# A change to a kernel

A Trainium2 kernel in Tile. Each change is traced through the code before it is run; then its result is given, and at the end why.

## The inputs

From the reference program:

~~~python
D_MODEL = 1024
BATCH = 1
SEQ = 128
DEPTH = 2
DEC_BATCH = 1
DEC_SEQ = 512
PAST_LEN = 128
GRID_W = 64
W_A = D_MODEL // 2
N_POOL_GROUPS = 4
POOL_GROUP = W_A // N_POOL_GROUPS
POOL_HALF = (1, 2, 4, 8)
N_HEADS_B = 8
HEAD_DIM_B = (D_MODEL // 2) // N_HEADS_B
W_B = N_HEADS_B * HEAD_DIM_B
WIN_H = 8
WIN_W = 16
W_C = D_MODEL // 2
W_D = D_MODEL // 2
CONV_C = 3
CONV_D = 31
N_EVEN = (DEPTH + 1) // 2
N_ODD = DEPTH // 2
IN_EVEN = 2 * W_A + 4 * W_B
IN_ODD = 4 * W_C + 3 * W_D
EPS = 1e-6
kernel_name = "hybrid_pool_natten_conv_dit_step"
_drawn_inputs = setup_inputs
def setup_inputs(seed: int = 0) -> dict:
    key = jax.random.key(seed)
    ks = jax.random.split(key, 24)
    nrm = lambda k, s: jax.random.normal(k, s, jnp.float32)
    D = D_MODEL
    return {
        "x_prompt": nrm(ks[0], (BATCH, SEQ, D)),
        "x_sample": nrm(ks[1], (DEC_BATCH, DEC_SEQ, D)),
        "cache_k": nrm(ks[2], (DEC_BATCH, N_EVEN, N_HEADS_B, PAST_LEN, HEAD_DIM_B)),
        "cache_v": nrm(ks[3], (DEC_BATCH, N_EVEN, N_HEADS_B, PAST_LEN, HEAD_DIM_B)),
        "c": nrm(ks[4], (DEC_BATCH, D)),
        "c_ctx": nrm(ks[5], (D,)),
        "norm_g": 1.0 + 0.02 * nrm(ks[6], (DEPTH, D)),
        "w_mod": 0.5 * D ** -0.5 * nrm(ks[7], (DEPTH, D, 3 * D)),
        "b_mod": 0.02 * nrm(ks[8], (DEPTH, 3 * D)),
        "w_in_even": D ** -0.5 * nrm(ks[9], (N_EVEN, D, IN_EVEN)),
        "w_pool": POOL_GROUP ** -0.5 * nrm(ks[10], (N_EVEN, N_POOL_GROUPS, POOL_GROUP, POOL_GROUP)),
        "pool_scale": 1.0 + 0.1 * nrm(ks[11], (N_EVEN, W_A)),
        "rpb": 0.1 * nrm(ks[12], (N_EVEN, N_HEADS_B, 2 * WIN_H - 1, 2 * WIN_W - 1)),
        "w_out_even": (W_A + W_B) ** -0.5 * nrm(ks[13], (N_EVEN, W_A + W_B, D)),
        "w_in_odd": D ** -0.5 * nrm(ks[14], (N_ODD, D, IN_ODD)),
        "conv_c": CONV_C ** -0.5 * nrm(ks[15], (N_ODD, CONV_C, W_C)),
        "conv_d": CONV_D ** -0.5 * nrm(ks[16], (N_ODD, CONV_D, W_D)),
        "conv_d_b": 0.02 * nrm(ks[17], (N_ODD, W_D)),
        "ln_g": 1.0 + 0.02 * nrm(ks[18], (N_ODD, W_D)),
        "ln_b": 0.02 * nrm(ks[19], (N_ODD, W_D)),
        "w_out_odd": (W_C + W_D) ** -0.5 * nrm(ks[20], (N_ODD, W_C + W_D, D)),
        "final_g": 1.0 + 0.02 * nrm(ks[21], (D,)),
    }
def setup_inputs(seed=0):
    import zlib
    import numpy as np
    out = dict(_drawn_inputs(seed))
    spreads = {}
    factors = {'cache_k': 6.021,
     'cache_v': 5.076,
     'norm_g': 2.86,
     'pool_scale': 3.759,
     'rpb': 64.0,
     'conv_d_b': 26.039,
     'ln_g': 64.0,
     'ln_b': 64.0,
     'final_g': 7.36}
    for name, (base, spread) in spreads.items():
        noise = np.random.default_rng([zlib.crc32(name.encode()), seed]).standard_normal(out[name].shape)
        drawn = base * np.exp(spread * noise) if base else spread * noise
        out[name] = __import__('jax').numpy.asarray(drawn.astype(out[name].dtype))
    for name, factor in factors.items():
        out[name] = (out[name] * factor).astype(out[name].dtype)
    return out
~~~

## The kernel

This version passes the check below. Parts that the changes do not touch are left out, as marked.

~~~python
from contextlib import ExitStack
from functools import partial
import numpy as np
import concourse.bacc as bacc
import concourse.bass as bass
import concourse.tile as tile
from concourse import mybir
from concourse.bass_utils import run_bass_kernel_spmd
from concourse.masks import make_identity
F32 = mybir.dt.float32
F32R = mybir.dt.float32r
BF16 = mybir.dt.bfloat16
AF = mybir.ActivationFunctionType
ALU = mybir.AluOpType
ET = mybir.EngineType
AX = mybir.AxisListType
P = 128
D = 1024
NK = 8
TP = 128
TS = 512
T = TP + TS
H0 = 384
PB = 128
HALVES = ((0, H0), (H0, T))
AHEAD = 2
FILL_P, FILL_V, FILL_O, FILL_A = (2, 1, 1, 1, 1, 1, 0, 1, 0), (2, 2, 2, 2), (1, 1), 8
GW = 64
ROWS = 8
NH = 8
HD = 64
EPS = 1e-6
NEG = -1e30
RB = 15 * 31
RBW = 576
STEPS = ((1, 2, 1), (1, 2, 1), (1, 2, 1), (1, 2, 1)) + ((1, 2, 1), (1, 2, 1), (1, 2, 1), (1, 1, 1)) * 2
STEPS += ((1, 1, 0), (1, 2, 0), (1, 1, 0), (1, 1, 1))
PADC = 15
TG = TP + PADC + TS + 1
UPAD = 8
SMALL = [
    ("norm_g", 2 * NK), ("b_mod", 2 * 3 * NK), ("pool_scale", 4), ("conv_c", 4 * 3),
    ("conv_d", 4 * 31), ("conv_d_b", 4), ("ln_g", 4), ("ln_b", 4), ("final_g", NK), ("mask_i", 32), ("mask_e", 2),
]
OFF = {}
_o = 0
for _n, _s in SMALL:
    OFF[_n] = (_o, _o + _s)
    _o += _s
NSMALL = _o
def build(nc, tc, ctx, a):
    V, S, G, PE = nc.vector, nc.scalar, nc.gpsimd, nc.tensor
    PS = bass.MemoryType.PSUM
    const = ctx.enter_context(tc.tile_pool(name="const", bufs=1))
    hpool = ctx.enter_context(tc.tile_pool(name="hpool", bufs=1))
    opool = ctx.enter_context(tc.tile_pool(name="opool", bufs=16))
    wpool = ctx.enter_context(tc.tile_pool(name="wpool", bufs=4))
    cond = const.tile([P, 2 * NK], F32, name="cond")
    small = const.tile([P, NSMALL], F32, name="small")
    def sm(name):
        lo, hi = OFF[name]
        return small[:, lo:hi]
    def view(t, off, dims):
        return bass.AP(tensor=t.tensor, offset=t.offset + off, ap=[list(t.ap[0])] + [list(d) for d in dims])
    def two(t, n):
        return t.rearrange("p (a b) -> p a b", b=n)
    conds = const.tile([P, NK, 32], F32, name="conds")
    G.memset(conds, 0.0)
    eps = const.tile([P, 1], F32, name="eps")
    G.memset(eps, EPS)
    eps2 = const.tile([P, 1], F32, name="eps2")
    ones = const.tile([P, P], F32, name="ones")
    G.memset(ones, 1.0 / D)
    warm = ones.bitcast(BF16)
    sel = const.tile([P, 4, P], F32, name="sel")
    G.memset(sel, 0.0)
    for g in range(4):
        G.memset(sel[32 * g:32 * g + 1, g, :], 1.0)
    ident = const.tile([P, P], F32, name="ident")
    make_identity(nc, ident)
    fold = const.tile([P, 4], F32, name="fold")
    G.tensor_tensor(view(fold, 0, [[2, 2], [1, 2]]), view(ident, 0, [[32, 2], [1, 2]]), view(ident, 64, [[32, 2], [1, 2]]),
                    op=ALU.add)
    mod = [const.tile([P, 3, NK, 2], F32, name=f"mod{l}") for l in range(2)]
    hs = [const.tile([P, NK, 2], F32, name=f"hs{l}") for l in range(2)]
    h_hi = [hpool.tile([P, T], F32R, name=f"h_hi{k}") for k in range(NK)]
    h_lo = [hpool.tile([P, T], F32R, name=f"h_lo{k}") for k in range(NK)]
    def behind(op, prev):
        tc.add_manual_dep(op.ins, prev.ins.name,
                          mybir.DependencyInfo(mybir.DependencyClass.NoSync, mybir.DependencyReason.DATA), reason="order")
    pins = []
    roots = []
    def split(hi, lo, src):
        op = S.copy(hi, src)
        for prev in pins:
            behind(op, prev)
        V.tensor_tensor(lo, src, hi.bitcast(F32), op=ALU.subtract)
    def dma_w(src, eng=S):
        raw = wpool.tile([P, D], F32, name="w_raw", bufs=2)
        eng.dma_start(raw, src)
        return raw
    def split_w(raw):
        hi = wpool.tile([P, D], F32R, name="w_hi")
        lo = wpool.tile([P, D], F32R, name="w_lo")
        split(hi, lo, raw)
        return hi, lo
    order = [a["w_in_even"][m] for m in (4, 0, 5, 1, 6, 2, 7, 3)]
    order += [a["w_v"][:, k * D:(k + 1) * D] for k in range(4)]
    order += [a["w_in_even"][m + i] for i in range(4) for m in (8, 12)] + [a["w_in_even"][23]]
    order += [a["w_out_even"][m] for m in range(NK)]
    order += [a["w_in_odd"][m] for m in (20, 16, 21, 17, 22, 18, 23, 19)]
    order += [a["w_in_odd"][m + i] for i in range(4) for m in (4, 8, 12, 0)]
    order += [a["w_in_odd"][m] for m in range(24, 28)]
    order += [a["w_out_odd"][m] for m in range(NK)]
    ready, live, pre = [], [], []
    def prefetch():
        while order and len(pre) < 2:
            pre.append(dma_w(order.pop(0), nc.sync))
    def ahead():
        while (order or pre) and len(live) + len(ready) < 4 and len(ready) < AHEAD:
            ready.append(split_w(pre.pop(0) if pre else dma_w(order.pop(0))))
    def next_w(free=0, more=True):
        del live[:free]
        ahead()
        live.append(ready.pop(0))
        if more:
            ahead()
        return live[-1]
    def ahead_behind(op):
        pins.append(op)
        ahead()
        pins.clear()
    def mm_k(ps, w, x_hi, x_lo, k, first, last, hs_=(0, 1)):
        hi, lo = w
        ks = slice(k * P, (k + 1) * P)
        trips = ((hi, x_hi), (hi, x_lo), (lo, x_hi))
        for i, (ww, xx) in enumerate(trips):
            for hf in hs_:
                t0, t1 = HALVES[hf]
                PE.matmul(ps[:, PB + t0:PB + t1], ww[:, ks], xx[k][:, t0:t1],
                          start=(first and i == 0), stop=(last and i == 2))
    def mtile(pool, x_hi, x_lo, more=True):
        w = next_w(len(live), more)
        ps = pool.tile([P, 1024], F32, name="mm")
        for k in range(NK):
            mm_k(ps, w, x_hi, x_lo, k, k == 0, k == NK - 1)
        return ps
    def full(ps):
        return ps[:, PB:PB + T]
    def ps_sample(ps):
        return view(ps, PB, [[384, 2], [1, 256]])
    def ps_prompt(ps):
        return ps[:, PB + 256:PB + 384]
    def tok_sample(t):
        return view(t, 0, [[384, 2], [1, 256]])
    SEGS = ((0, slice(256, 384)), (1, None))
    def seg_view(t, seg):
        return tok_sample(t) if seg is None else t[:, seg]
    def stat_add(stat, acc, n, on, first, last):
        w = n // 4
        for g in range(4):
            PE.matmul(stat[32 * g:32 * g + 32, 0:w], on[:, 0:32], acc[:, g * w:(g + 1) * w], start=first, stop=last,
                      tile_position=(0, 32 * g))
    def rsqrt_bcast(stat, rs, bc, n, scale=1.0):
        w = n // 4
        roots.append(S.activation(rs[:, 0:w], stat[:, 0:w], AF.Sqrt, bias=eps, scale=scale))
        op = V.reciprocal(rs[:, 0:w], rs[:, 0:w])
        for g in range(4):
            PE.matmul(bc(g, w), sel[:, g, :], rs[:, 0:w], start=True, stop=True)
        return op
    bm = [sm("b_mod").rearrange("p (l j k) -> p l j k", l=2, j=3)[:, l] for l in range(2)]
    ng = [sm("norm_g").rearrange("p (l k) -> p l k", l=2)[:, l] for l in range(2)]
    def mod_scale(l, k0, n):
        V.scalar_tensor_tensor(hs[l][:, k0:k0 + n, :], mod[l][:, 1, k0:k0 + n, :], 1.0,
                               ng[l][:, k0:k0 + n].unsqueeze(2).broadcast_to([P, n, 2]), op0=ALU.add, op1=ALU.mult)
    def make_h(l, k, xr, tmp):
        h = tmp.tile([P, T], F32, name="h32")
        for c, seg in SEGS:
            S.activation(seg_view(h, seg), seg_view(xr, seg), AF.Identity, bias=mod[l][:, 0, k, c:c + 1],
                         scale=hs[l][:, k, c:c + 1])
        S.copy(h_hi[k], h)
        return h
    w_in = a["w_in_even"]
    gb = [None] * 4
    ga = [None] * 4
    def silu_gb(ps, name):
        t = opool.tile([P, T], F32, name=name, tag="o")
        S.activation(t, full(ps), AF.Silu)
        return t
    def natural(t, mh):
        return view(t, 32 * mh, [[8, 4], [GW, 8], [1, 8]])
    def grouped(ps, mh):
        return view(ps, PB + 384 * mh, [[64, 4], [8, 8], [1, 8]])
    def silu_ga(ps, name):
        t = opool.tile([P, T], F32, name=name, tag="o")
        for mh in range(2):
            S.activation(natural(t, mh), grouped(ps, mh), AF.Silu)
        S.activation(t[:, TS:T], ps_prompt(ps), AF.Silu)
        return t
    modc = ExitStack()
    modp = modc.enter_context(tc.tile_pool(name="modp", bufs=2, side="right"))
    condb = modp.tile([P, 2, D], F32, name="condb", bufs=1)
    junk = modp.tile([P, D], BF16, name="junk", bufs=1)
    wts = []
    by_hand = []
    todo = [(0, 2, d) for d in range(NK)] + [(1, j, d) for j in (1, 0, 2) for d in range(NK)]
    done = {}
    def dma_wt():
        if len(wts) < len(todo):
            wt = modp.tile([P, D], F32, name="wt")
            nc.sync.dma_start(wt, a["w_modT"][todo[len(wts)]])
            wts.append(wt)
    def fill_mod(n):
        for _ in range(min(n, len(todo))):
            dma_wt()
            l, j, d = todo.pop(0)
            wt = wts.pop(0)
            for c in range(2):
                op = V.scalar_tensor_tensor(junk, wt, 1.0, condb[:, c, :], op0=ALU.mult, op1=ALU.mult,
                                            accum_out=mod[l][:, j, d, c:c + 1])
                if not by_hand:
                    tc.keep_in_program_order(op)
            if d == NK - 1:
                m = mod[l][:, j]
                V.tensor_tensor(m, m, bm[l][:, j].unsqueeze(2).broadcast_to([P, NK, 2]), op=ALU.add)
                if j == 1:
                    mod_scale(l, 0, NK)
    pmm = ctx.enter_context(tc.tile_pool(name="pmm", bufs=2, space=PS))
    with ExitStack() as st:
        sp = st.enter_context(tc.tile_pool(name="start", bufs=1))
        tmp = st.enter_context(tc.tile_pool(name="starttmp", bufs=2))
        pp = st.enter_context(tc.tile_pool(name="startps", bufs=1, space=PS))
        st.enter_context(tc.manual_schedule(engines={ET.PE, ET.Activation, ET.DVE, ET.SP}))
        wm_f = a["w_mod"]
        def load_mod(d, n=2):
            for j in range(n):
                t = tmp.tile([P, NK, P], F32, name="wm", bufs=11)
                nc.sync.dma_start(t.rearrange("p k n -> p (k n)"), wm_f[len(wms) % 2, d])
                wms.append(t)
        wms = []
        nc.sync.dma_start(cond, a["cond"])
        xk = [opool.tile([P, T], F32, name=f"x{k}", tag="o") for k in range(NK)]
# ... lines 243 to 249 left out
        def macc():
            return pp.tile([P, 512], F32, name="modacc", bufs=1)
        mtr = pp.tile([P, 512], F32, name="modtr", bufs=1)
        bc = pp.tile([P, 1024], F32, name="mm")
        def keep_warm(n):
            for _ in range(n):
                PE.matmul(bc[:, 0:256], warm[:, 0:P], warm, start=True, stop=True)
# ... lines 257 to 259 left out
        for k in range(NK):
            sq = tmp.tile([P, T], F32, name="sq", bufs=3)
# ... lines 262 to 265 left out
        rs = sp.tile([P, T // 4], F32, name="rs")
        r0 = opool.tile([P, T], F32, name="r0", tag="o")
# ... lines 268 to 271 left out
        def mod_rows(d):
            acc = macc()
            for k in range(NK):
                for j in range(2):
                    g = 2 * (k % 2) + j
                    PE.matmul(acc[32 * g:32 * g + 32, 0:P], conds[:, k, :], wms[2 * d + j][:, k, :],
                              start=(k < 2), stop=(k >= NK - 2), tile_position=(0, 32 * g))
            rows = tmp.tile([P, P], F32, name="mod_rows")
            V.tensor_copy(rows, acc[:, 0:P])
            return rows
        def mod_fin(d, rows):
            PE.matmul(mtr[:, 384:388], rows, fold, start=True, stop=True)
            V.tensor_tensor(mod[0][:, 0:2, d, :], two(mtr[:, 384:388], 2),
                            bm[0][:, 0:2, d].unsqueeze(2).broadcast_to([P, 2, 2]), op=ALU.add)
            mod_scale(0, d, 1)
        def xr(k):
            V.tensor_tensor(two(xk[k], 320), two(xk[k], 320), bc2 if k < 2 else two(r0, 320), op=ALU.mult)
        h32 = {}
        def hk(k):
            h32[k] = make_h(0, k, xk[k], tmp)
        def lo(k):
            V.tensor_tensor(h_lo[k], h32[k], h_hi[k].bitcast(F32), op=ALU.subtract)
        def warm_up(n):
            for _ in range(n):
                PE.matmul(mtr[:, 160:288], warm[:, 0:P], warm[:, 0:P], start=True, stop=True)
        rows = mod_rows(0)
        for g in range(4):
            PE.matmul(bc[:, (g // 2) * 512 + (g % 2) * 160:(g // 2) * 512 + (g % 2 + 1) * 160], sel[:, g, :], rs,
                      start=True, stop=True)
        mod_fin(0, rows)
        xr(0)
        first = [split_w(raws[0])]
        load_mod(2, 1)
        raws.append(dma_w(w_in[22], nc.sync))
        load_mod(2, 1)
        load_mod(3)
        load_mod(4)
        fps = [pmm.tile([P, 1024], F32, name="mm") for _ in range(2)]
        def mains(k, ts=(0, 1, 2)):
            for i in ts:
                mm_k(fps[i], first[i], h_hi, h_lo, k, k == 0, k == NK - 1)
        warm_up(12)
        rows = mod_rows(1)
        load_mod(5)
        xr(1)
        hk(0)
        lo(0)
        warm_up(12)
        mod_fin(1, rows)
        first.append(split_w(raws[1]))
        mains(0, (0,))
        hk(1)
        lo(1)
        warm_up(6)
        mains(0, (1,))
        S.copy(two(r0, 320), bc2)
        fps.append(pp.tile([P, 1024], F32, name="mm"))
        rows = mod_rows(2)
        mains(1, (0,))
        mod_fin(2, rows)
        xr(2)
        first.append(split_w(raws[2]))
        load_mod(6)
        hk(2)
        mains(1, (1,))
        rows = mod_rows(3)
        load_mod(7)
        cb = a["condb"]
        nc.sync.dma_start(condb, bass.AP(tensor=cb.tensor, offset=cb.offset, ap=[[0, P], [1, 2 * D]]))
        dma_wt()
        raws.append(dma_w(order.pop(0), nc.sync))
        xr(3)
        lo(2)
        mains(0, (2,))
        mod_fin(3, rows)
        hk(3)
        xr(4)
        mains(1, (2,))
        for k in range(2, NK):
            if k < NK - 2:
                rows = mod_rows(k + 2)
            if k < NK - 1:
                lo(k + 1)
            if k == NK - 2:
                ready.append(split_w(raws[3]))
            mains(k, (0,))
            if k < NK - 2:
                mod_fin(k + 2, rows)
                hk(k + 2)
            if k == 4:
                S.activation(condb, condb, AF.Silu)
            if k < NK - 3:
                xr(k + 3)
            mains(k, (1, 2))
        for i in range(3):
            gb[i] = silu_gb(fps[i], f"gb{i}")
    attc = ExitStack()
    att = attc.enter_context(tc.tile_pool(name="att", bufs=2))
    ctxv = att.tile([P, 512], F32, name="ctxv", bufs=1)
    vt = att.tile([P, 5, 512], F32, name="vt", bufs=1)
    NB = 2
    bias = [att.tile([P, 1280], F32, name=f"bias{j}", bufs=1) for j in range(NB)]
    mps = ExitStack()
    ps_s = mps.enter_context(tc.tile_pool(name="ps_s", bufs=2, space=PS))
    ps_t = mps.enter_context(tc.tile_pool(name="ps_t", bufs=1, space=PS))
    ps_o = mps.enter_context(tc.tile_pool(name="ps_o", bufs=1, space=PS))
    mixc = ExitStack()
    mix = mixc.enter_context(tc.tile_pool(name="mix", bufs=2))
    rf = a["rpb"]
    for j in range(NB):
        G.memset(bias[j][:, 0:128], 0.0)
        G.memset(bias[j][:, 384:512], 0.0)
        G.memset(view(bias[j], 640, [[384, 2], [1, 128]]), 0.0)
    raw_b = []
    def load_raw(i, rows=range(8)):
        if rows[0] == 0:
            raw_b[:] = [att.tile([P, 2, 256], F32, name="raw_b", bufs=1)]
        t = raw_b[0]
        for r in rows:
            for m in range(2):
                p0 = 64 * m + 8 * r
                nc.sync.dma_start(t[p0:p0 + 8], bass.AP(
                    tensor=rf.tensor, offset=rf.offset + 2 * i * RBW + 31 * r + 8 * m + 24,
                    ap=[[1, 8], [RBW, 2], [1, 256]]))
    bs = [[t[:, 128:512], t[:, 512:896], t[:, 0:384], t[:, 896:1280]] for t in bias]
    def bias_inner(j):
        t = bias[j]
        ab = t[:, 128:384]
        G.tensor_tensor(view(ab, 0, [[64, 4], [8, 8], [1, 8]]), view(raw_b[0][:, j, :], 248, [[-8, 4], [-31, 8], [-1, 8]]),
                        view(sm("mask_i"), 0, [[8, 4], [0, 8], [1, 8]]), op=ALU.add)
        G.tensor_copy(view(t, 512, [[256, 2], [1, 128]]), two(ab, 128))
    def bias_edge(j):
        for s in range(2):
            G.tensor_scalar(view(bias[j], 896 + 256 * s, [[64, 2], [8, 8], [1, 8]]),
                            view(raw_b[0][:, j, :], 240, [[-8, 2], [-31, 8], [-1, 8]]), sm("mask_e")[:, s:s + 1], None,
                            op0=ALU.add)
    UW = UPAD + TS + UPAD + TP + UPAD
    U0, U1 = UPAD, UPAD + TS + UPAD
    wp = mix.tile([P, 4, P], F32, name="wp", bufs=1)
    nc.sync.dma_start(wp, a["w_pool"])
    def pool_mixer(g):
        half = (1, 2, 4, 8)[g]
        u = mix.tile([P, UW], F32, name="u", bufs=1)
        inv = mix.tile([P, T], F32, name="inv", bufs=1)
        iv = a["inv"][g]
        nc.sync.dma_start(inv, bass.AP(tensor=iv.tensor, offset=iv.offset, ap=[[0, P], [1, T]]))
        for z in (slice(0, U0), slice(U0 + TS, U1), slice(U1 + TP, UW)):
            G.memset(u[:, z], 0.0)
        ps = mtile(pmm, h_hi, h_lo, False)
        for mh in range(2):
            S.copy(natural(u[:, U0:U0 + TS], mh), grouped(ps, mh))
        op = S.copy(u[:, U1:U1 + TP], ps_prompt(ps))
        ahead_behind(op)
        cur, w = u, 1
        while w < 2 * half:
            nx = mix.tile([P, UW], F32, name="ub", bufs=2)
            V.tensor_tensor(nx[:, 0:UW - 2 * w + 1], cur[:, 0:UW - 2 * w + 1], cur[:, w:UW - w + 1], op=ALU.add)
            cur, w = nx, 2 * w
        p = mix.tile([P, T], F32, name="pp")
        for j, (c, seg) in enumerate(SEGS):
            o, n = ((U1, TP), (U0, TS))[j]
            pv, ivv = seg_view(p, seg), seg_view(inv, seg)
            wsum, uu = cur[:, o - half:o - half + n], u[:, o:o + n]
            if seg is None:
                wsum, uu = two(wsum, 256), two(uu, 256)
            V.tensor_tensor(pv, wsum, ivv, op=ALU.mult)
            V.tensor_tensor(pv, pv, uu, op=ALU.subtract)
        return p
    def pool_out(g, p):
        ps = pmm.tile([P, 1024], F32, name="mm")
        for t0, t1 in HALVES:
            PE.matmul(ps[:, PB + t0:PB + t1], wp[:, g, :], p[:, t0:t1], start=True, stop=True)
        ao = mix.tile([P, T], F32, name="ao", bufs=1)
        sc = sm("pool_scale")[:, g:g + 1]
        V.scalar_tensor_tensor(tok_sample(ao), ps_sample(ps), sc, two(ga[g][:, 0:TS], 256), op0=ALU.mult, op1=ALU.mult)
        V.scalar_tensor_tensor(ao[:, 256:384], ps_prompt(ps), sc, ga[g][:, TS:T], op0=ALU.mult, op1=ALU.mult)
        hi = opool.tile([P, T], F32R, name="o_hi", tag="o")
        lo = opool.tile([P, T], F32R, name="o_lo", tag="o")
        split(hi, lo, ao)
        o_hi[g], o_lo[g] = hi, lo
    o_hi = [None] * NK
    o_lo = [None] * NK
    fill_mod(FILL_P[0])
    pend = None
    for g in range(4):
        ga[g] = silu_ga(mtile(pmm, h_hi, h_lo), f"ga{g}")
        fill_mod(FILL_P[1 + 2 * g])
        p = pool_mixer(g)
        if pend:
            pool_out(*pend)
        pend = (g, p)
        if g == 1:
            load_raw(0)
        fill_mod(FILL_P[2 + 2 * g])
    vps = [ps_s.tile([P, 512], F32, name="ps_s") for _ in range(2)]
    vps += [ps_t.tile([P, 512], F32, name="ps_t"), ps_o.tile([P, 512], F32, name="ps_o")]
    vps.append(pmm.tile([P, 1024], F32, name="mm")[:, 0:512])
    vsl = [slice(0, 128), slice(128, 256), slice(384, 512), slice(512, 640), slice(256, 384)]
    for k2 in range(4):
        fill_mod(FILL_V[k2])
        hi, lo = next_w(len(live))
        for k in (2 * k2, 2 * k2 + 1):
            whi, wlo = (t[:, (k % 2) * 512:(k % 2) * 512 + 512] for t in (hi, lo))
            for c in range(5):
                for n, (xx, ww) in enumerate(((h_hi, whi), (h_hi, wlo), (h_lo, whi))):
                    PE.matmul(vps[c], xx[k][:, vsl[c]], ww, start=(k == 0 and n == 0), stop=(k == NK - 1 and n == 2))
        if k2 == 1:
            pool_out(*pend)
    for c in range(5):
        S.copy(vt[:, c, :], vps[c])
    nc.sync.dma_start(a["out_v"], vt[:, 4, :])
    nc.sync.dma_start(ctxv, a["cache_v"])
    mixc.close()
    atc = ExitStack()
    atp = atc.enter_context(tc.tile_pool(name="atp", bufs=2))
    HR = (slice(0, 64), slice(64, 128))
    st_ = [{} for _ in range(4)]
    kl = atp.tile([P, 2, T], F32R, name="kl", bufs=1)
    for hh in range(2):
        G.memset(kl[HR[1 - hh], hh, :].bitcast(F32), 0.0)
    def ctx_in(i):
        cs = atp.tile([P, 2, P], F32, name="ctxk", bufs=1)
        nc.sync.dma_start(cs, a["cache_k"][:, i])
        st_[i]["cs"] = cs
    low, credit = [], [-1.0, -6.0]
    def spend(act, dve):
        credit[0] -= act
        credit[1] -= dve
    def later(act, dve, fn, tag=None, front=False):
        low.insert(0 if front else len(low), (act, dve, fn, tag))
    def emit_low(n):
        act, dve, fn, _ = low.pop(n)
        spend(act, dve)
        fn()
    def force(tag):
        last = max([n for n, it in enumerate(low) if it[3] == tag], default=-1)
        for _ in range(last + 1):
            emit_low(0)
    def drain(us):
        for n in range(2):
            credit[n] = min(credit[n] + us, 1.0)
        while True:
            if not low and spare[0] > 0 and todo:
                spare[0] -= 1
                fill_later()
            if not low or credit[0 if low[0][0] else 1] <= 0:
                return
            emit_low(0)
    spare = [FILL_A]
    def fill_later():
        dma_wt()
        l, j, d = todo.pop(0)
        wt = wts.pop(0)
        def half(c):
            V.scalar_tensor_tensor(junk, wt, 1.0, condb[:, c, :], op0=ALU.mult, op1=ALU.mult,
                                   accum_out=mod[l][:, j, d, c:c + 1])
        def end():
            m = mod[l][:, j]
            V.tensor_tensor(m, m, bm[l][:, j].unsqueeze(2).broadcast_to([P, NK, 2]), op=ALU.add)
            if j == 1:
                mod_scale(l, 0, NK)
        for c in range(2):
            later(0, 1.26, partial(half, c))
        if d == NK - 1:
            later(0, 0.25, end)
    def split_later(hi, lo, src, tag, cost):
        later(cost[0], 0, lambda: S.copy(hi, src), tag)
        later(0, cost[1], lambda: V.tensor_tensor(lo, src, hi.bitcast(F32), op=ALU.subtract), tag)
    def next_w_later(free):
        del live[:free]
        force("w%d" % id(ready[0][0]))
        live.append(ready.pop(0))
        while (order or pre) and len(live) + len(ready) < 4 and len(ready) < AHEAD:
            raw = pre.pop(0) if pre else dma_w(order.pop(0), nc.sync)
            hi = wpool.tile([P, D], F32R, name="w_hi")
            lo = wpool.tile([P, D], F32R, name="w_lo")
            ready.append((hi, lo))
            tag = "w%d" % id(hi)
            split_later(hi, lo, raw, tag, (0.95, 1.14))
            later(0, 0.01, prefetch, tag)
        return live[-1]
    def k_in(i, ps):
        kh = atp.tile([P, 2, T], F32R, name="kh")
        k32 = atp.tile([P, TP], F32, name="k32", bufs=1)
        cs = st_[i]["cs"]
        def high(hh):
            hr, ot = HR[hh], HR[1 - hh]
            S.copy(tok_sample(kh[hr, hh, :]), ps_sample(ps[hr]))
            nc.sync.dma_start(tok_sample(kh[ot, hh, :]).bitcast(F32), tok_sample(kh[hr, hh, :]).bitcast(F32))
        def rest():
            S.copy(kh[:, :, 256:384], cs)
            S.copy(k32, ps_prompt(ps))
            nc.sync.dma_start(a["out_k"][i], k32)
        for hh in range(2):
            later(0.5, 0, partial(high, hh), "kh%d" % i)
        later(0.55, 0, rest, "kh%d" % i)
        st_[i].update(kh=kh, kps=ps, k32=k32)
    def k_lo(i):
        kh, ps, cs = (st_[i][n] for n in ("kh", "kps", "cs"))
        def low_part(hh):
            hr = HR[hh]
            V.tensor_tensor(tok_sample(kl[hr, hh, :]), ps_sample(ps[hr]), tok_sample(kh[hr, hh, :]).bitcast(F32),
                            op=ALU.subtract)
            V.tensor_tensor(kl[hr, hh, 256:384], cs[hr, hh], kh[hr, hh, 256:384].bitcast(F32), op=ALU.subtract)
        force("kh%d" % i)
        for hh in (1, 0):
            later(0, 0.85, partial(low_part, hh), "kl%d" % i, True)
    def q_in(i, ps, m):
        qq = atp.tile([P, 2, TS], F32R, name="qq")
        q32 = atp.tile([P, TP], F32, name="q32")
        pieces = [(hh, slice(o, o + 2 * n), view(ps[HR[hh]], PB + off, [[step, 2], [1, n]]), n)
                  for hh in range(2) for o, off, step, n in ((0, 64, 320, 192), (384, 0, 576, 64))]
        def high(hh, qs, src, n):
            S.activation(two(qq[HR[hh], hh, qs], n), src, AF.Copy, scale=0.125)
        def low_part(hh, qs, src, n):
            V.scalar_tensor_tensor(two(qq[HR[1 - hh], hh, qs], n), src, 0.125, two(qq[HR[hh], hh, qs].bitcast(F32), n),
                                   op0=ALU.mult, op1=ALU.subtract)
        for p in pieces:
            later(0.4 if p[3] > 64 else 0.2, 0, partial(high, *p), m)
        later(0.2, 0, lambda: S.activation(q32, ps_prompt(ps), AF.Copy, scale=0.125), m)
        for p in pieces:
            later(0, 0.47 if p[3] > 64 else 0.2, partial(low_part, *p), m)
        st_[i].update(qq=qq, q32=q32, pts={}, sns={})
    def scores(i, b):
        c = st_[i]
        sps = [ps_s.tile([P, 512], F32, name="ps_s") for _ in range(2)]
        for hh in range(2):
            qv = c["qq"][:, hh, 128 * b:128 * b + 128]
            for n, kk in enumerate((c["kh"], kl)):
                km = kk[:, hh, 128 * b:128 * b + 384] if b < 3 else view(kk[:, hh, :], 0, [[256, 3], [1, 128]])
                PE.matmul(sps[hh][:, 0:384], qv, km, start=(n == 0), stop=(n == 1))
        sns = []
        for hh in range(2):
            sn = atp.tile([P, 384], F32, name="sn", bufs=4)
            mx = atp.tile([P, 1], F32, name="mx", bufs=4)
            V.tensor_tensor_reduce(out=sn, in0=sps[hh][:, 0:384], in1=bs[hh][b], scale=-1.0, scalar=3e38,
                                   op0=ALU.add, op1=ALU.min, accum_out=mx)
            sume = atp.tile([P, 1], F32, name="sume", bufs=4)
            S.activation(sn, sn, AF.Exp, bias=mx, scale=-1.0, accum_out=sume)
            sns.append([sn, sume])
        spend(1.2, 0.96)
        c["sns"][b] = sns
    def norm(i, b):
        for it in st_[i]["sns"][b]:
            rc = atp.tile([P, 1], F32, name="rc", bufs=4)
            dg = atp.tile([P, P], F32, name="dg")
            V.reciprocal(rc, it[1])
            V.tensor_scalar(dg, ident, rc, None, op0=ALU.mult)
            it[1] = dg
        spend(0, 0.5)
    def prompt_scores(i):
        c = st_[i]
        mx = atp.tile([P, 2], F32, name="mx2")
        sume = atp.tile([P, 2], F32, name="sume2")
        sn = atp.tile([P, 256], F32, name="snp", tag="snp", bufs=1)
        s2 = two(sn, P)
        spp = [pool.tile([P, 512], F32, name=pool.name) for pool in (ps_s, ps_t)]
        for hh in range(2):
            PE.matmul(spp[hh][:, 0:P], c["q32"][HR[hh]], c["k32"][HR[hh]], start=True, stop=True)
            V.tensor_reduce(mx[:, hh:hh + 1], spp[hh][:, 0:P], axis=AX.X, op=ALU.max)
        V.tensor_scalar(mx, mx, -1.0, None, op0=ALU.mult)
        for hh in range(2):
            S.activation(s2[:, hh, :], spp[hh][:, 0:P], AF.Exp, bias=mx[:, hh:hh + 1], scale=1.0,
                         accum_out=sume[:, hh:hh + 1])
        rc = atp.tile([P, 2], F32, name="rc2")
        def scale():
            V.reciprocal(rc, sume)
            V.tensor_tensor(s2, s2, rc.unsqueeze(2).broadcast_to([P, 2, P]), op=ALU.mult)
        spend(0.8, 0.7)
        later(0, 0.4, scale, "snp%d" % i, True)
        c["snp"] = sn
    def flip(pool, sn, n, name="pt", dg=ident):
        tps = pool.tile([P, 512], F32, name=pool.name)
        for k in range(n):
            PE.matmul(tps[:, k * P:(k + 1) * P], sn[:, k * P:(k + 1) * P], dg, start=True, stop=True)
        pt = atp.tile([P, n * P], F32, name=name, tag="pt" if n == 3 else "snp", bufs=2 if n == 3 else 1)
        S.copy(pt, tps[:, 0:n * P])
        return pt
    def values(i, b):
        c = st_[i]
        if b == 0:
            c["po"] = ps_o.tile([P, 512], F32, name="ps_o")
        keys = ((0, 1, -1), (1, -1, 2), (-1, 2, 3), (0, -1, 3))[b]
        for n, k in enumerate(keys):
            for hh in range(2):
                h = 2 * i + hh
                vv = (ctxv if k < 0 else vt[:, k, :])[:, h * HD:(h + 1) * HD]
                PE.matmul(c["po"][HR[hh], b * P:(b + 1) * P], vv, c["pts"][b][hh][:, n * P:(n + 1) * P],
                          start=(n == 0), stop=(n == 2))
    def values_prompt(i):
        c = st_[i]
        pop = ps_s.tile([P, 512], F32, name="ps_s")
        for hh in range(2):
            h = 2 * i + hh
            PE.matmul(pop[HR[hh], 0:P], vt[:, 4, h * HD:(h + 1) * HD], c["ptp"][:, hh * P:(hh + 1) * P], start=True,
                      stop=True)
        popc = atp.tile([P, P], F32, name="popc", bufs=1)
        S.copy(popc, pop[:, 0:P])
        c["popc"] = popc
    def gate_b(i):
        c = st_[i]
        po = c["po"]
        bo = atp.tile([P, T], F32, name="bo", bufs=1)
        def half(rh):
            r0_ = 32 * rh
            for m0 in (1, 4):
                V.tensor_tensor(view(bo, 384 * rh + 8 * m0, [[8, 3], [GW, 4], [1, 8]]),
                                view(po, 64 * (m0 - 1) + r0_, [[64, 3], [8, 4], [1, 8]]),
                                view(gb[i], 64 * m0 + (128 if m0 > 3 else 0) + r0_, [[64, 3], [8, 4], [1, 8]]), op=ALU.mult)
            V.tensor_tensor(view(bo, 384 * rh, [[56, 2], [GW, 4], [1, 8]]),
                            view(po, 384 + r0_, [[64, 2], [8, 4], [1, 8]]),
                            view(gb[i], r0_, [[576, 2], [8, 4], [1, 8]]), op=ALU.mult)
        def end():
            V.tensor_tensor(bo[:, 256:384], c["popc"], gb[i][:, 256:384], op=ALU.mult)
            o_hi[4 + i] = opool.tile([P, T], F32R, name="o_hi", tag="o")
            o_lo[4 + i] = opool.tile([P, T], F32R, name="o_lo", tag="o")
        for rh in range(2):
            later(0, 0.48, partial(half, rh), "po")
        later(0, 0.2, end, "po")
        later(0.64, 0, lambda: S.copy(o_hi[4 + i], bo), "o%d" % i)
        later(0, 0.74, lambda: V.tensor_tensor(o_lo[4 + i], bo, o_hi[4 + i].bitcast(F32), op=ALU.subtract), "o%d" % i)
    def gb3_in(ps):
        gb[3] = opool.tile([P, T], F32, name="gb3", tag="o")
        S.copy(gb[3], full(ps))
    early = []
    def stream():
        m = 0
        def begin(free):
            nonlocal m
            w = next_w_later(free)
            force(m - 2)
            m += 1
            return w, pmm.tile([P, 1024], F32, name="mm")
# ... lines 705 to 732 left out
    with tc.manual_schedule(engines={ET.PE, ET.Activation, ET.DVE, ET.Pool, ET.SP}):
        work = stream()
        def feed(n):
            for _ in range(n):
                if next(work, StopIteration) is StopIteration:
                    drain(0.5)
                    return
                drain(0.75)
        def flips(n):
            i, b = divmod(n, 4)
            c = st_[i]
            if b == 1:
                force("snp%d" % i)
                c["ptp"] = flip(ps_s, c["snp"], 2, "ptp")
                spend(0.35, 0)
            c["pts"][b] = [flip(pool, sn, 3, dg=dg) for pool, (sn, dg) in zip((ps_t, ps_s), c["sns"][b])]
            spend(0.85, 0)
            drain(0.8)
        def outs(n):
            i, b = divmod(n, 4)
            if b == 1:
                values_prompt(i)
            if b == 0:
                force("po")
            values(i, b)
            if b == 3:
                gate_b(i)
            drain(0.6)
# ... lines 761 to 800 left out
        feed(99)
        while low:
            emit_low(0)
        for w, ps in early:
# ... lines 805 to 810 left out
    lp = ctx.enter_context(tc.tile_pool(name="lp", bufs=2))
    pl3 = ctx.enter_context(tc.tile_pool(name="pl3", bufs=1, space=PS))
    pst = ctx.enter_context(tc.tile_pool(name="pst", bufs=1, space=PS))
    class Rot:
        n = 1
        def tile(self, *args, **kw):
            self.n += 1
            return (pl3 if self.n % 3 == 2 else pmm).tile(*args, **kw)
    pl = Rot()
    x2 = [lp.tile([P, T], F32, name=f"x2_{k}", bufs=1) for k in range(NK)]
    def reload_x(m):
        t = lp.tile([P, TG], F32, name="xre", tag=f"cv{m % 4}", bufs=1)[:, 0:T]
        nc.sync.dma_start(t, a["xN"][:, m])
        return t
    accs = lp.tile([P, T], F32, name="sq_acc2", bufs=1)
    def finish(l, m, ps, res, hs_):
# ... lines 827 to 841 left out
        sq = lp.tile([P, T], F32, name="sq2", tag="sq2")[:, t0:t1]
# ... lines 843 to 846 left out
    def norm_half(hf, stat, sq, bc):
        t0, t1 = HALVES[hf]
        rs = lp.tile([P, 96], F32, name="rs2")
        stat_add(stat, sq, t1 - t0, ones, False, True)
        op = rsqrt_bcast(stat, rs, lambda g, w: bc[:, g * w:(g + 1) * w], t1 - t0)
        return bc[:, 0:t1 - t0], op
    NG = 3
    def out_proj(l, res_of, emit):
        if not early:
            live.clear()
            ws = [next_w() for _ in range(3)]
            early.extend(pl.tile([P, 1024], F32, name="mm") for _ in ws)
# ... lines 859 to 862 left out
        for m in range(NK - NG):
            ps = early.pop(0) if early else mtile(pl, o_hi, o_lo)
            finish(l, m, ps, res_of(m), (0, 1))
            if l == 0 and m < len(FILL_O):
                fill_mod(FILL_O[m])
        ms = list(range(NK - NG, NK))
        live.clear()
        ws = [next_w() for _ in ms]
        res = [res_of(m) for m in ms]
        pss = [pl.tile([P, 1024], F32, name="mm") for _ in ms]
        later = []
        for hf, (t0, t1) in enumerate(HALVES):
            for n, m in enumerate(ms):
# ... lines 876 to 879 left out
                for k in range(NK):
                    mm_k(pss[n], ws[n], o_hi, o_lo, k, k == 0, k == NK - 1, (hf,))
                    if m == NK - 1 and k == 5:
                        stat = pst.tile([P, 512], F32, name="stat")
                        stat_add(stat, accs[:, t0:t1], t1 - t0, ones, True, False)
                last = finish(l, m, pss[n], res[n], (hf,))
            if l == 1 and hf == 1:
                spare = pl.tile([P, 1024], F32, name="mm")
# ... lines 888 to 890 left out
            else:
                bc = pst.tile([P, 512], F32, name="bc")
# ... lines 893 to 906 left out
    def emit_h(hf, bc):
        t0, t1 = HALVES[hf]
        def step(k):
            xr = lp.tile([P, H0], F32, name="xr2")
            segs = ((1, 0, 256), (0, 256, 384)) if hf == 0 else ((1, H0, T),)
            for c, a0, a1 in segs:
                b0, b1 = a0 - t0, a1 - t0
                V.scalar_tensor_tensor(xr[:, b0:b1], x2[k][:, a0:a1], hs[1][:, k, c:c + 1], bc[:, b0:b1],
                                       op0=ALU.mult, op1=ALU.mult)
            for c, a0, a1 in segs:
                S.activation(h_hi[k][:, a0:a1], xr[:, a0 - t0:a1 - t0], AF.Identity, bias=mod[1][:, 0, k, c:c + 1])
            for c, a0, a1 in segs:
                V.scalar_tensor_tensor(h_lo[k][:, a0:a1], xr[:, a0 - t0:a1 - t0], mod[1][:, 0, k, c:c + 1],
                                       h_hi[k][:, a0:a1].bitcast(F32), op0=ALU.add, op1=ALU.subtract)
# ... lines 921 to 923 left out
    GWD = TG + 2 * PADC
    fill_mod(99)
    modc.close()
    lq = ctx.enter_context(tc.tile_pool(name="lq", bufs=2))
    gl = [lq.tile([P, GWD], F32, name=f"gl{i}", bufs=1) for i in range(4)]
# ... lines 929 to 932 left out
    def glu(i, psb, psa):
        sg = lq.tile([P, T], F32, name="sg", tag="tmp")
        sig = S.activation(sg, full(psb), AF.Sigmoid)
        V.tensor_tensor(two(gl[i][:, PADC:PADC + TS], 256), ps_sample(psa), tok_sample(sg), op=ALU.mult)
        V.tensor_tensor(gl[i][:, G1:G1 + TP], ps_prompt(psa), sg[:, 256:384], op=ALU.mult)
        return sig
# ... lines 939 to 941 left out
    lps = [pl.tile([P, 1024], F32, name="mm") for _ in lead]
# ... lines 943 to 958 left out
    def put_o(j, t):
        o_hi[j] = opool.tile([P, T], F32R, name="o_hi", tag="o")
        o_lo[j] = opool.tile([P, T], F32R, name="o_lo", tag="o")
        split(o_hi[j], o_lo[j], t)
    CW = 1 + TS + 1 + TP + 1
    for i in range(4):
        psc = mtile(pl, h_hi, h_lo)
        cs = lq.tile([P, T], F32, name="cs", tag="tmp")
        S.copy(cs, full(psc))
        pc = lq.tile([P, CW], F32, name="pc", bufs=1)
# ... lines 969 to 973 left out
        c3 = lq.tile([P, CW - 2], F32, name="c3", bufs=1)
# ... lines 975 to 978 left out
        sgc = lq.tile([P, T], F32, name="sgc", tag="tmp")
        S.activation(sgc, full(psg), AF.Silu)
        psb = mtile(pl, h_hi, h_lo)
        co = lq.tile([P, T], F32, name="co", tag="tmp")
# ... lines 983 to 986 left out
    def gate_d(i):
        psg = mtile(pl, h_hi, h_lo)
        gd[i] = opool.tile([P, T], F32, name="gd", tag="o")
        S.activation(gd[i], full(psg), AF.Silu)
# ... lines 991 to 994 left out
    for i in range(4):
        z = lp.tile([P, TG], F32, name="cv", tag=f"cv{i}", bufs=1)
# ... lines 997 to 1000 left out
    GH = ((0, TG // 2), (TG // 2, TG))
    def total(name, parts):
        acc = lq.tile([P, TG], F32, name="lnacc", bufs=1)
        V.tensor_tensor(acc, parts[0], parts[1], op=ALU.add)
        V.tensor_tensor(acc, acc, parts[2], op=ALU.add)
        V.tensor_tensor(acc, acc, parts[3], op=ALU.add)
        return acc
    mu = total("mu", cv)
    sqs = [gl[i][:, 0:TG] for i in range(4)]
    for t0, t1 in GH:
        ps = pst.tile([P, 512], F32, name="bc")
# ... lines 1012 to 1017 left out
    for t0, t1 in GH:
        stat = pst.tile([P, 512], F32, name="stat")
        rs = lp.tile([P, 96], F32, name="rs2")
        bc = pst.tile([P, 512], F32, name="bc")
# ... lines 1022 to 1025 left out
    for i in range(4):
        zd = lq.tile([P, TG], F32, name="zd", tag="tmp")
        S.activation(zd, cv[i], AF.Silu, bias=sm("ln_b")[:, i:i + 1], scale=sm("ln_g")[:, i:i + 1])
        do = lq.tile([P, T], F32, name="do", tag="tmp")
# ... lines 1030 to 1032 left out
    def emit_y(hf, bc):
        t0, t1 = HALVES[hf]
        n = t1 - t0
        if hf == 0:
            ys = [lq.tile([P, 2, H0], F32, name="y", bufs=4) for _ in range(4)]
        else:
            ys = [two(lq.tile([P, GWD], F32, name="y1", tag=f"gl{i}", bufs=1)[:, 0:2 * n], n) for i in range(4)]
        def step(m):
            y = ys[m // 2]
            V.scalar_tensor_tensor(y[:, m % 2, 0:n], x2[m][:, t0:t1], sm("final_g")[:, m:m + 1], bc,
                                   op0=ALU.mult, op1=ALU.mult)
            if hf and m > NK - 3:
                (nc.sync if m % 2 else S).dma_start(a["out_y"][:, m, t0:t1], y[:, m % 2, 0:n])
            elif m % 2:
                nc.sync.dma_start(a["out_y"][:, m - 1:m + 1, t0:t1], y[:, :, 0:n])
        return [partial(step, m) for m in range(NK)]
    out_proj(1, lambda m: x2[m], emit_y)
def chunks(w):
    n = w.shape[1] // P
    return np.ascontiguousarray(w.reshape(NK, P, n, P).transpose(2, 1, 0, 3).reshape(n, P, D))
def vec(v):
    return v.reshape(-1, P).T
def kernel(x_prompt, x_sample, cache_k, cache_v, c, c_ctx, norm_g, w_mod, b_mod, w_in_even, w_pool, pool_scale,
           rpb, w_out_even, w_in_odd, conv_c, conv_d, conv_d_b, ln_g, ln_b, w_out_odd, final_g):
    A = {k: np.asarray(v) for k, v in locals().items()}
# ... lines 1058 to 1060 left out
    def chan(s):
        return np.ascontiguousarray(np.concatenate([s[:256], xp, s[256:]], axis=0).T.reshape(NK, P, T).transpose(1, 0, 2))
# ... lines 1063 to 1105 left out
    for n, v in arr.items():
        ins["in_" + n] = v
        aps[n] = nc.dram_tensor("in_" + n, v.shape, F32, kind="ExternalInput").ap()
    for n, s in (("y", (P, NK, T)), ("k", (4, P, TP)), ("v", (P, 512))):
        aps["out_" + n] = nc.dram_tensor("out_" + n, s, F32, kind="ExternalOutput").ap()
# ... lines 1111 to 1120 left out
~~~

## The check

Each version is built for the chip and then run in the instruction-level simulator with its race detector on. The run must end, and the outputs must be finite and agree with the reference within bounds. A version can fail by a data race, a semaphore race, a deadlock, NaN or inf, wrong values, a read of memory that it has not written, or a refusal by the build. The simulator fills memory that was never written with NaN and refuses most reads of bytes that still belong to an earlier tile. Tile gives a tile its slot at its first write; tiles of one tag take their slots in the order in which the code first writes them, while other ready work may be reordered; a deadlock over slots is found when the kernel is built.

## Change 1, to the kernel above

~~~diff
--- before.py
+++ after.py
@@ -24,7 +24,7 @@
 PB = 128
 HALVES = ((0, H0), (H0, T))
 AHEAD = 2
-FILL_P, FILL_V, FILL_O, FILL_A = (2, 1, 1, 1, 1, 1, 0, 1, 0), (2, 2, 2, 2), (1, 1), 8
+FILL_P, FILL_V, FILL_O, FILL_A = (2, 1, 1, 1, 1, 1, 0, 1, 0), (2, 2, 2, 2), (1, 1), 0
 GW = 64
 ROWS = 8
 NH = 8
@@ -493,7 +493,7 @@
         cs = atp.tile([P, 2, P], F32, name="ctxk", bufs=1)
         nc.sync.dma_start(cs, a["cache_k"][:, i])
         st_[i]["cs"] = cs
-    low, credit = [], [-1.0, -6.0]
+    low, credit = [], [-1.0, -8.0]
     def spend(act, dve):
         credit[0] -= act
         credit[1] -= dve
~~~

### Trace

1. The diff has two hunks.
   - Hunk 1 sets `FILL_A` from 8 to 0. It is read in `spare = [FILL_A]`, which `drain` tests with `spare[0] > 0 and todo`. It touches how many `todo` entries are consumed by `fill_later`, and so the `wt` tag (bufs=2), `junk`, `condb` and `mod[l]`.
   - Hunk 2 sets the initial `credit` from `[-1.0, -6.0]` to `[-1.0, -8.0]`. It touches when DVE items of `low` are emitted inside the manually scheduled attention block.

2. Count the `todo` entries. The list has 8 entries `(0, 2, d)` plus 24 entries for layer 1, in the order j = 1, 0, 2: 32 in all. `FILL_P` sums to 2+1+1+1+1+1+0+1+0 = 8. `FILL_V` sums to 8. So 16 are consumed before attention: all of (0,2) and all of (1,1), with `mod_scale(1, 0, NK)` run at the end of the latter. Before the change, attention took up to 8 more, (1,0,0..7). `FILL_O` takes 1+1, and `fill_mod(99)` takes what remains.

3. Is `mod[1][:, 0]` written before it is read when those 8 are no longer done in attention? The readers are `emit_h`'s `mod[1][:, 0, k, c:c + 1]`, in `S.activation` and in `h_lo`. `emit_h` is passed to `out_proj(0, ...)`, whose call falls in or near left-out lines 921 to 923. The printed order then is `GWD = ...`, `fill_mod(99)`, `modc.close()`. Inside `out_proj`, `fill_mod(FILL_O[m])` runs for m = 0 and 1 when l == 0, one entry each. With 16 left at entry, these do (1,0,0) and (1,0,1). Entries (1,0,2..7) and the bias add at `d == NK - 1` are left for a later call.

4. Where are the `emit_h` steps emitted relative to `fill_mod(99)`? `out_proj` takes `emit` as an argument, and the `emit_y` counterpart is called as `out_proj(1, lambda m: x2[m], emit_y)` with nothing after it. For layer 1, the last statement of `build` is that call, so the steps returned by `emit` must be run inside `out_proj`. The same function with `emit_h` therefore runs its steps inside `out_proj(0, ...)` for at least the first half, unless the omitted lines treat l == 0 differently. That call likely precedes the `fill_mod(99)` line, since `h_hi` for layer 1 feeds `lps` after it.

5. Could the left-out lines call `fill_mod` before `out_proj`'s emission? Lines 859 to 862 belong to the `early` branch, 876 to 879 are inside the half loop, and 893 to 906 hold the tail. `FILL_O = (1, 1)` suits the passing version: 24 done, then 2 of (1,2,·), and 6 remaining for `fill_mod(99)`. (1,2) is the gate used by `finish(1, ...)`, so its completion after `out_proj(0)` is in time. The split matches a design in which (1,0) must be complete by the end of attention. A filling call in the hidden lines cannot be excluded, but no printed line indicates one.

6. What would the reads see? `const.tile` `mod1` has no memset. Columns j = 0, d = 2..7 would be unwritten at the read by `S.activation(h_hi[k]..., bias=mod[1][:, 0, k, c:c + 1])` for k = 2. Dependency tracking follows traced order, so a later write becomes a write-after-read and cannot supply the value. For k = 0 and 1 the value lacks `bm`, a wrong finite number. The `mod1` tile does hold a slot through its j = 1 writes, so k = 2 reads bytes that no instruction has written: NaN in the simulator.

7. Does the leftover in attention get done by another route? `fill_later` is reached only through `drain` with `spare[0] > 0`; 0 fails at once. `while low: emit_low(0)` empties only queued items. Hidden lines 705 to 732 and 761 to 800 belong to `stream` and the attention loop; nothing printed shows filling there.

8. Does `credit` -8.0 break anything alone? `drain` adds up to 0.75 per step of `feed`, and DVE items wait longer; but every consumer uses `force(tag)`, which emits in order through the last tagged item. `while low` ends the queue. Tiles such as `raw` in `w_raw` keep their order of first writes. The queue order is the same list with no fills, so this closes as timing only.

9. Do `wt` slots stay sound? `dma_wt` at the `start` block gives one lookahead tile; each fill loads one and pops one. With `by_hand` unseen, the pairing is unchanged.

10. Weighing: emission of the layer 1 modulation from `mod[1][:, 0]` precedes its fill on every schedule, given the printed structure. The first visible event is a read of unwritten or NaN `mod1` bytes as a bias at k = 2, with the unbiased k = 0 and 1 values ahead of it only finite errors. The forecast is that the check reports a read of never-written memory, with NaN the close alternative.

Verdict before the run: it reads memory that it has not written, or goes out of bounds (chance of passing: 8 in 100).

### Result

The version read memory that it had not written, or went out of bounds.

~~~text
RuntimeError: Attempt to read data for sbuf tensor mod1_90 (id: 16) accessed memory that's uninitialized
~~~

## Trying a fix

Steps 3 to 6 found this: `mod1_90` in the message is `mod[1]`, whose shift columns `FILL_A = 0` leaves unfilled before `emit_h`. The message names no column. `FILL_O` has to supply the eight lost fills; its m loop precedes the halves that likely emit `emit_h`.

~~~diff
--- before.py
+++ after.py
@@ -25,5 +25,5 @@
 HALVES = ((0, H0), (H0, T))
 AHEAD = 2
-FILL_P, FILL_V, FILL_O, FILL_A = (2, 1, 1, 1, 1, 1, 0, 1, 0), (2, 2, 2, 2), (1, 1), 0
+FILL_P, FILL_V, FILL_O, FILL_A = (2, 1, 1, 1, 1, 1, 0, 1, 0), (2, 2, 2, 2), (2, 2, 2, 2, 2), 0
 GW = 64
 ROWS = 8
~~~

Sixteen entries remain at `out_proj(0, ...)`. Two at each of m = 0 to 4 finish the eight shift entries and their bias add at m = 3, then leave six for `fill_mod(99)`, as in the passing version. Each `wt` is loaded one entry ahead into two slots that earlier vector reads release, so no new space is needed. The remaining risk is an ordering fault among the left-out lines of `out_proj`; a pass is likely. Chance of passing: 89 in 100.

The patched version passed the check.

The run bears out that the unfilled shift columns were the fault; it was not run on a chip. The patch cures it, keeping both changed values, though the credit of -8.0 was not tested alone. "has to supply the eight lost fills" is too much: `FILL_O` already took two of (1,0), so six more suffice. The place of `emit_h` was a guess at left-out lines. A `fill_mod(8)` before `out_proj(0, ...)` is another likely place.

## Why change 1 failed

The rule is the checker's refusal of a read of bytes that nothing has written: a write later in program order cannot serve an earlier read. It comes from the check's terms; the order of fills and reads comes from the code. Before the change, attention could make up to eight fills, (1,0,0) to (1,0,7) with the `bm` add, ahead of `out_proj(0, ...)`. The printed lines do not show how many it made; with the two of `FILL_O`, six were enough.

A chip would be harmed: layer 1 would add stale SBUF bytes as shift for k from 2 to 7, and k = 0 and 1 would lack `bm`. Not run on a chip.

The trace in hindsight. The forecast was right. Steps 2 and 3 decided it, by their count of the entries consumed before `emit_h` reads; step 5's 24, 2 and 6 for the passing kernel hold if attention spent all eight.

Step 8 goes too far with "every consumer uses `force(tag)`": the printed calls force "w", "kh", "snp", "po" and `m - 2`, while no printed line forces the "kl" or "o" tags. Its "The queue order is the same list with no fills" is not shown either: `later` with `front` set puts an item ahead of all that still waits, as `k_lo` and `prompt_scores` do, so the credit can change the order in which items are emitted. The patched version passed with the credit still at -8.0, which agrees with that step's conclusion for this kernel.

Steps 4 and 5 rested on left-out lines for where the `emit_h` steps run. The failure and the pass of the patched version, which moves the fills into the m loop of `out_proj`, both agree with their reading. Step 6's k = 2 fits the message, which names only the tile.

To carry over. When a budget for filler work is cut, count which queue entries each remaining call consumes, and check that the entries a later read needs come before it in program order, not in a final catch-all call that follows the read.
